# FFN tail rework: all remaining hidden tiles through the block product, a merged last down pass, and new homes for the norm scratch tiles

A Trainium2 kernel in Tile, reviewed for correctness before it was run.

## The reference

~~~python
import jax, jax.numpy as jnp
from jax import lax
import numpy as np
D_MODEL = 1024
BATCH = 1
SEQ = 1024
DEPTH = 1
GRID_W = 64
NA_HEAD_DIM = 64
NA_WIDTH = D_MODEL // 2
NA_HEADS = NA_WIDTH // NA_HEAD_DIM
NA_WIN_H = 8
NA_WIN_W = 16
GLA_HEADS = 4
GLA_KEY_WIDTH = D_MODEL // 4
GLA_VAL_WIDTH = D_MODEL // 2
GLA_DK = GLA_KEY_WIDTH // GLA_HEADS
GLA_DV = GLA_VAL_WIDTH // GLA_HEADS
GLA_GATE_RANK = 16
GLA_GATE_TAU = 16.0
GLA_CHUNK = 64
D_FF = 2816
ALPHA = (2 * DEPTH) ** 0.25
BETA = (8 * DEPTH) ** -0.25
LN_EPS = 1e-5
RMS_EPS = 1e-6
IN_SIZES = (NA_WIDTH, NA_WIDTH, NA_WIDTH,
            GLA_KEY_WIDTH, GLA_KEY_WIDTH,
            GLA_VAL_WIDTH, GLA_VAL_WIDTH,
            GLA_GATE_RANK, GLA_GATE_RANK,
            D_MODEL, D_MODEL)
N_IN = 3 * NA_WIDTH + 2 * GLA_KEY_WIDTH + 2 * GLA_VAL_WIDTH + 2 * GLA_GATE_RANK + 2 * D_MODEL
kernel_name = "hybrid_na_gla_macaron_deepnorm"
def layer_norm(x, g, b):
    xf = x.astype(jnp.float32)
    mu = jnp.mean(xf, axis=-1, keepdims=True)
    var = jnp.mean(jnp.square(xf - mu), axis=-1, keepdims=True)
    y = (xf - mu) * lax.rsqrt(var + LN_EPS)
    return (y * g + b).astype(x.dtype)
def swiglu_ffn(x, w_gate, w_up, w_down):
    return (jax.nn.silu(x @ w_gate) * (x @ w_up)) @ w_down
def split_points():
    pts, acc = [], 0
    for sz in IN_SIZES[:-1]:
        acc += sz
        pts.append(acc)
    return pts
def neighborhood_attention(q, k, v, rpb):
    b, s, h, dh = q.shape
    rows = s // GRID_W
    kh = min(NA_WIN_H, rows)
    kw = NA_WIN_W
    grid = lambda t: t.reshape(b, rows, GRID_W, h, dh).transpose(0, 3, 1, 2, 4)
    qg = grid(q) * (dh ** -0.5)
    kg, vg = grid(k), grid(v)
    cols = jnp.arange(GRID_W)
    col_start = jnp.clip(cols - kw // 2, 0, GRID_W - kw)
    col_idx = col_start[:, None] + jnp.arange(kw)[None, :]
    dc_idx = col_idx - cols[:, None] + (kw - 1)
    rpb_c = rpb[:, :, dc_idx]
    def row_block(args):
        r, q_r = args
        r_start = jnp.clip(r - kh // 2, 0, rows - kh)
        k_band = lax.dynamic_slice_in_dim(kg, r_start, kh, axis=2)
        v_band = lax.dynamic_slice_in_dim(vg, r_start, kh, axis=2)
        k_sel = k_band[:, :, :, col_idx]
        v_sel = v_band[:, :, :, col_idx]
        dr_idx = r_start + jnp.arange(kh) - r + (NA_WIN_H - 1)
        bias = jnp.take(rpb_c, dr_idx, axis=1).transpose(0, 2, 1, 3)
        scores = jnp.einsum('bhqd,bhiqjd->bhqij', q_r, k_sel).astype(jnp.float32)
        scores = scores + bias[None].astype(jnp.float32)
        p = jax.nn.softmax(scores.reshape(b, h, GRID_W, kh * kw), axis=-1)
        p = p.reshape(b, h, GRID_W, kh, kw).astype(v.dtype)
        return jnp.einsum('bhqij,bhiqjd->bhqd', p, v_sel)
    out = lax.map(row_block, (jnp.arange(rows), qg.transpose(2, 0, 1, 3, 4)))
    return out.transpose(1, 0, 3, 2, 4).reshape(b, s, h * dh)
def gla_direction(q, k, v, log_a, include_diag):
    c = q.shape[3]
    b_cum = jnp.cumsum(log_a, axis=3)
    b_last = b_cum[:, :, :, -1:, :]
    q_t = q * jnp.exp(b_cum)
    k_t = k * jnp.exp(-b_cum)
    mask = jnp.tril(jnp.ones((c, c), dtype=bool), k=0 if include_diag else -1)
    attn = jnp.where(mask, jnp.einsum('bhncd,bhnsd->bhncs', q_t, k_t), 0.0)
    o_intra = jnp.einsum('bhncs,bhnse->bhnce', attn, v)
    k_end = k * jnp.exp(b_last - b_cum)
    state_add = jnp.einsum('bhncd,bhnce->bhnde', k_end, v)
    chunk_decay = jnp.exp(b_last[:, :, :, 0, :])
    def step(state, inp):
        dec, add = inp
        return dec[..., None] * state + add, state
    init = jnp.zeros(q.shape[:2] + (q.shape[-1], v.shape[-1]), q.dtype)
    _, states = lax.scan(step, init, (jnp.moveaxis(chunk_decay, 2, 0), jnp.moveaxis(state_add, 2, 0)))
    states = jnp.moveaxis(states, 0, 2)
    o_inter = jnp.einsum('bhncd,bhnde->bhnce', q_t, states)
    return o_intra + o_inter
def gla_bidirectional(q, k, v, g_out, dec_lr_f, dec_lr_b, w_dec2, b_dec, norm_g):
    bsz, s, _ = q.shape
    n = s // GLA_CHUNK
    f32 = jnp.float32
    def chunks(t, d):
        return t.astype(f32).reshape(bsz, n, GLA_CHUNK, GLA_HEADS, d).transpose(0, 3, 1, 2, 4)
    def unchunk(t):
        return t.transpose(0, 2, 3, 1, 4).reshape(bsz, s, GLA_HEADS, GLA_DV)
    qs = q * (GLA_DK ** -0.5)
    log_a_f = jax.nn.log_sigmoid((dec_lr_f @ w_dec2[0] + b_dec[0]).astype(f32)) / GLA_GATE_TAU
    log_a_b = jax.nn.log_sigmoid((dec_lr_b @ w_dec2[1] + b_dec[1]).astype(f32)) / GLA_GATE_TAU
    o_f = gla_direction(chunks(qs, GLA_DK), chunks(k, GLA_DK), chunks(v, GLA_DV),
                        chunks(log_a_f, GLA_DK), True)
    flip = lambda t: jnp.flip(t, axis=1)
    o_b = gla_direction(chunks(flip(qs), GLA_DK), chunks(flip(k), GLA_DK), chunks(flip(v), GLA_DV),
                        chunks(flip(log_a_b), GLA_DK), False)
    o = unchunk(o_f) + jnp.flip(unchunk(o_b), axis=1)
    o = o * lax.rsqrt(jnp.mean(jnp.square(o), axis=-1, keepdims=True) + RMS_EPS) * norm_g
    o = o * jax.nn.silu(g_out.astype(f32).reshape(bsz, s, GLA_HEADS, GLA_DV))
    return o.reshape(bsz, s, GLA_VAL_WIDTH).astype(q.dtype)
def hybrid_mixer(h, w_in, na_rpb, gla_w_dec2, gla_b_dec, gla_norm_g, w_branch_na, w_branch_gla, w_out):
    b, s, _ = h.shape
    proj = h @ w_in
    na_q, na_k, na_v, g_q, g_k, g_v, g_g, dlf, dlb, gate_na, gate_gla = jnp.split(proj, split_points(), axis=-1)
    heads = lambda t: t.reshape(b, s, NA_HEADS, NA_HEAD_DIM)
    y_na = neighborhood_attention(heads(na_q), heads(na_k), heads(na_v), na_rpb) @ w_branch_na
    y_gla = gla_bidirectional(g_q, g_k, g_v, g_g, dlf, dlb, gla_w_dec2, gla_b_dec, gla_norm_g) @ w_branch_gla
    merged = jax.nn.sigmoid(gate_na) * y_na + jax.nn.sigmoid(gate_gla) * y_gla
    return merged @ w_out
def setup_inputs(seed: int = 0) -> dict:
    key = jax.random.key(seed)
    ks = jax.random.split(key, 24)
    L, D, F = DEPTH, D_MODEL, D_FF
    nrm = lambda k, shape, scale: jax.random.normal(k, shape, jnp.float32) * scale
    col_scale = jnp.concatenate([jnp.full((sz,), BETA if i in (2, 5) else 1.0, jnp.float32)
                                 for i, sz in enumerate(IN_SIZES)])
    return {
        "x": nrm(ks[0], (BATCH, SEQ, D), 1.0),
        "ffn1_w_gate": nrm(ks[1], (L, D, F), D ** -0.5),
        "ffn1_w_up": nrm(ks[2], (L, D, F), D ** -0.5),
        "ffn1_w_down": nrm(ks[3], (L, F, D), BETA * F ** -0.5),
        "ln1_g": 1.0 + nrm(ks[4], (L, D), 0.02),
        "ln1_b": nrm(ks[5], (L, D), 0.02),
        "w_in": nrm(ks[6], (L, D, N_IN), D ** -0.5) * col_scale,
        "na_rpb": nrm(ks[7], (L, NA_HEADS, 2 * NA_WIN_H - 1, 2 * NA_WIN_W - 1), 0.02),
        "gla_w_dec2": nrm(ks[8], (L, 2, GLA_GATE_RANK, GLA_KEY_WIDTH), GLA_GATE_RANK ** -0.5),
        "gla_b_dec": nrm(ks[9], (L, 2, GLA_KEY_WIDTH), 0.01),
        "gla_norm_g": 1.0 + nrm(ks[10], (L, GLA_DV), 0.02),
        "w_branch_na": nrm(ks[11], (L, NA_WIDTH, D), NA_WIDTH ** -0.5),
        "w_branch_gla": nrm(ks[12], (L, GLA_VAL_WIDTH, D), GLA_VAL_WIDTH ** -0.5),
        "w_out": nrm(ks[13], (L, D, D), BETA * D ** -0.5),
        "ln2_g": 1.0 + nrm(ks[14], (L, D), 0.02),
        "ln2_b": nrm(ks[15], (L, D), 0.02),
        "ffn2_w_gate": nrm(ks[16], (L, D, F), D ** -0.5),
        "ffn2_w_up": nrm(ks[17], (L, D, F), D ** -0.5),
        "ffn2_w_down": nrm(ks[18], (L, F, D), BETA * F ** -0.5),
        "ln3_g": 1.0 + nrm(ks[19], (L, D), 0.02),
        "ln3_b": nrm(ks[20], (L, D), 0.02),
    }
def reference(x, ffn1_w_gate, ffn1_w_up, ffn1_w_down, ln1_g, ln1_b, w_in, na_rpb, gla_w_dec2,
              gla_b_dec, gla_norm_g, w_branch_na, w_branch_gla, w_out, ln2_g, ln2_b,
              ffn2_w_gate, ffn2_w_up, ffn2_w_down, ln3_g, ln3_b):
    for l in range(DEPTH):
        x = layer_norm(ALPHA * x + 0.5 * swiglu_ffn(x, ffn1_w_gate[l], ffn1_w_up[l], ffn1_w_down[l]),
                       ln1_g[l], ln1_b[l])
        x = layer_norm(ALPHA * x + hybrid_mixer(x, w_in[l], na_rpb[l], gla_w_dec2[l], gla_b_dec[l],
                                                gla_norm_g[l], w_branch_na[l], w_branch_gla[l], w_out[l]),
                       ln2_g[l], ln2_b[l])
        x = layer_norm(ALPHA * x + 0.5 * swiglu_ffn(x, ffn2_w_gate[l], ffn2_w_up[l], ffn2_w_down[l]),
                       ln3_g[l], ln3_b[l])
    return x
_drawn_inputs = setup_inputs
def setup_inputs(seed=0):
    import zlib
    import numpy as np
    out = dict(_drawn_inputs(seed))
    spreads = {}
    factors = {'ln1_g': 2.734,
     'na_rpb': 200.0,
     'gla_w_dec2': 3.431,
     'gla_b_dec': 50.86,
     'gla_norm_g': 21.801,
     'ln2_g': 2.842,
     'ln2_b': 2.844,
     'ln3_g': 22.753,
     'ln3_b': 23.683,
     'ln1_b': 3.271}
    for name, (base, spread) in spreads.items():
        noise = np.random.default_rng([zlib.crc32(name.encode()), seed]).standard_normal(out[name].shape)
        drawn = base * np.exp(spread * noise) if base else spread * noise
        out[name] = __import__('jax').numpy.asarray(drawn.astype(out[name].dtype))
    for name, factor in factors.items():
        out[name] = (out[name] * factor).astype(out[name].dtype)
    return out
~~~

## The kernel before

This version passed the check below.

Parts that the change does not touch are left out, as marked.

~~~python
from contextlib import ExitStack
import numpy as np
import concourse.bass as bass
import concourse.tile as tile
from concourse import mybir
from concourse._compat import with_exitstack
F32 = mybir.dt.float32
F32R = mybir.dt.float32r
BF16 = mybir.dt.bfloat16
U32 = mybir.dt.uint32
AF = mybir.ActivationFunctionType
ALU = mybir.AluOpType
AX = mybir.AxisListType
PSUM = bass.MemoryType.PSUM
DRAM = bass.MemoryType.DRAM
P = 128
D = 1024
S = 1024
KD = D // P
HF = 512
FT = 22
BLOCKS = ((0, 6), (6, 6), (12, 6), (18, 4))
ALPHA = float(np.float32(2.0 ** 0.25))
LN_EPS = 1e-5
RMS_EPS = 1e-6
NEG = -1.0e30
HOIST = 100
WARM = 15
GLA_D0 = 6.0
GLA_T0 = 23.7
GLA_DT = 31.1
GLA_OUT = (21.4, 30.7, 30.7, 42.7)
NA_T0 = 3.3
FIRST = (1, 2, 4, 8)
STEP = 0.65
LAGS_A = (5.0, 9.5, 8.0, 2.0)
LAGS_B = (2.6, 5.5, 4.7, 1.3)
LAGS_3A = (5.0, 8.0, 9.2, 1.7)
LAGS_3B = (5.0, 7.0, 5.7, 0.2)
GAP_3A = 2.0
# ... lines 41 to 43 left out
LN_POOL = (1, 2, 3, 5)
COL0 = (0, 8, 24, 40)
COLW = (24, 32, 32, 24)
BOFF = (0, 288, 288, 672)
NBIAS = 960
@with_exitstack
def hybrid_layer(ctx, tc, xT, wg1, wu1, wd1, wg2, wu2, wd2, wcol, wnv, wgv, wdl, wgate,
                 wbr, wout, lnp, bias, dec2, bdec, ng, ident_d, masks_d, ln3, outT, outN):
    nc = tc.nc
    ln_lags = {(0, 0): (LAGS_A, 2.0), (0, 1): (LAGS_B, 0.0),
               (2, 0): (LAGS_3A, GAP_3A), (2, 1): (LAGS_3B, GAP_3B)}
    def pool(stack, name, bufs=1, space=None):
        kw = dict(name=name, bufs=bufs)
        if space is not None:
            kw["space"] = space
        if space is not DRAM:
            kw["reuse_waits"] = "tile"
        return stack.enter_context(tc.tile_pool(**kw))
    cpool = pool(ctx, "cpool")
    xpool = pool(ctx, "xpool", 32)
    apool = pool(ctx, "apool", 16)
    wpool = pool(ctx, "wpool", 4)
    lp = pool(ctx, "lp")
    dense = pool(ctx, "dense", 4, PSUM)
    aux = pool(ctx, "aux", 1, PSUM)
    PE = mybir.EngineType.PE
# ... lines 70 to 74 left out
    def const(shape, dt, src, name):
        t = cpool.tile(shape, dt, tag=name, name=name)
        nc.sync.dma_start(t, src)
        return t
    def load_w(src, n, resident=False, ahead=HOIST):
        raw = wpool.tile([P, n], F32, tag="raw", name=nm("raw"), bufs=2)
        if resident:
            wh, wl = xpool.tile([P, n], F32R, tag="x", name=nm("wh")), \
                xpool.tile([P, n], F32R, tag="x", name=nm("wl"))
        else:
            wh = wpool.tile([P, n], F32R, tag="wh", name=nm("wh"))
            wl = wpool.tile([P, n], F32R, tag="wl", name=nm("wl"))
        with tc.high_priority(offset=ahead):
            nc.sync.dma_start(raw, src)
            nc.scalar.activation(wh, raw, AF.Copy)
            nc.vector.tensor_tensor(wl, raw, wh.bitcast(F32), ALU.subtract)
        return wh, wl
    def mm_steps(ps, w, rhs):
        wh, wl = w
        m = ps.shape[0]
        n = len(rhs)
        for k in range(n):
            xh, xl = rhs[k]
            a = wh[:, k * m:(k + 1) * m]
            nc.tensor.matmul(ps, a, xh, start=k == 0, stop=False)
            nc.tensor.matmul(ps, a, xl, start=False, stop=False)
            nc.tensor.matmul(ps, wl[:, k * m:(k + 1) * m], xh, start=False, stop=k == n - 1)
            yield STEP * ps.shape[-1] / HF
    def dps(shape=(P, HF)):
        return dense.tile(list(shape), F32, tag="d", name=nm("d"))
    def split(src, hi, lo):
        nc.scalar.activation(hi, src, AF.Copy)
        nc.vector.tensor_tensor(lo, src, hi.bitcast(F32), ALU.subtract)
    def xtile(s):
        return xpool.tile([P, HF], F32R, tag="x", name=nm(s))
    def atile(dt=F32):
        return apool.tile([P, HF], dt, tag="a", name=nm("a"))
    x = [[None, None] for _ in range(KD)]
    xr = [[None, None] for _ in range(KD)]
    def load_x(k, h):
        raw = atile()
        nc.sync.dma_start(raw, xT[k, :, h * HF:(h + 1) * HF])
        hi, lo = xtile("xh"), xtile("xl")
        split(raw, hi, lo)
        x[k][h] = (hi, lo)
        xr[k][h] = raw
    wz = cpool.tile([P, HF], BF16, tag="wz", name="wz")
    nc.vector.memset(wz, 1.0)
    pz = aux.tile([P, HF], F32, tag="o", name="pz", bufs=1)
    for _ in range(WARM):
        nc.tensor.matmul(pz, wz[:, :P], wz, start=True, stop=True)
    raw = wpool.tile([P, D], F32, tag="raw", name=nm("raw"), bufs=2)
    first = [wpool.tile([P, D], F32R, tag=t, name=nm(t)) for t in ("wh", "wl")]
    c0 = 0
    for c1 in FIRST:
        w = slice(c0 * P, c1 * P)
        nc.sync.dma_start(raw[:, w], wg1[0, :, w])
        split(raw[:, w], first[0][:, w], first[1][:, w])
        for k in range(c0, c1):
            load_x(k, 0)
        c0 = c1
    first = (tuple(first), load_w(wu1[0], D, ahead=0))
    for k in range(KD):
        load_x(k, 1)
    ident = const([P, P], F32, ident_d, "ident")
    lnt = const([P, 48], F32, lnp, "lnp")
    ones = cpool.tile([P, P], F32, tag="ones", name="ones")
    nc.gpsimd.memset(ones, 1.0)
    ones_r = cpool.tile([P, P], F32R, tag="ones_r", name="ones_r")
# ... lines 144 to 146 left out
    def at(delay, fn):
        uid[0] += 1
        pending.append((clock[0] + delay, uid[0], fn))
        pending.sort(key=lambda e: e[:2])
    def run(*streams):
        for st_ in streams:
            for cost in st_:
                clock[0] += cost
                while pending and pending[0][0] <= clock[0]:
                    pending.pop(0)[2]()
    def flush():
        while pending:
            clock[0] = max(clock[0], pending[0][0])
            pending.pop(0)[2]()
    def hoist():
        return tc.high_priority(offset=HOIST)
    class Norm:
        def __init__(self, n, idx, eps, sums, tmp, sink, lags, gap=0.0):
            self.z, self.n, self.g0, self.eps = [], n, idx * 16, eps
            self.sums, self.tmp_, self.sink, self.lags, self.gap = sums, tmp, sink, lags, gap
            self.pc = None
            self.done = 0
        def tmp(self, dt=F32):
            return self.tmp_(dt)[:, :self.n]
        def pst(self, tag, bufs=1):
            return aux.tile([P, HF], F32, tag=tag, name=nm("pl"), bufs=bufs)[:, :self.n]
        def add(self, z):
            self.z.append(z)
            d = len(self.z) - 1
            if d == 0:
                self.s = self.sums()[:, :self.n]
                self.q = self.sums()[:, :self.n]
            elif d == 1:
                nc.vector.tensor_tensor(self.s, self.z[0], z, ALU.add)
            elif d < 4:
                nc.vector.tensor_tensor(self.s, self.s, z, ALU.add)
                if d == 3:
                    self.sr = self.tmp(F32R)
                    nc.scalar.activation(self.sr, self.s, AF.Copy)
                    at(self.lags[0], self.shift)
            if self.pc is not None:
                self.centre()
        def shift(self):
            self.pc = self.pst("o")
            nc.tensor.matmul(self.pc, ones_r, self.sr, start=True, stop=True)
            nc.vector.scalar_tensor_tensor(self.s, self.pc, -4.0 / 512, self.s, ALU.mult, ALU.add)
            self.centre()
        def centre(self):
            while self.done < len(self.z):
                d, z = self.done, self.z[self.done]
                nc.vector.scalar_tensor_tensor(z, self.pc, -1.0 / 512, z, ALU.mult, ALU.add)
                if d == 0:
                    nc.scalar.activation(self.q, z, AF.Square)
                else:
                    sq = self.tmp()
                    nc.scalar.activation(sq, z, AF.Square)
                    (nc.gpsimd if d in LN_POOL else nc.vector).tensor_tensor(
                        self.q, self.q, sq, ALU.add)
                if d > 3:
                    nc.vector.tensor_tensor(self.s, self.s, z, ALU.add)
                self.done += 1
            if self.done == KD:
                at(self.lags[1], self.stats)
        def stats(self):
            with hoist():
                self.stats_()
        def stats_(self):
            nt4 = self.n // P
            sm = lp.tile([P, 8, 4], F32, tag="ln_sm", name=nm("ln_sm"), bufs=1)
            dl, ve, sd, r0, t1, r, ex, dl2 = (sm[:, i, :nt4] for i in range(8))
            for src, dst, tag in ((self.s, dl, "pt"), (self.q, ex, "o")):
                st = self.pst(tag)
                for t in range(nt4):
                    nc.tensor.transpose(st[:, t * P:(t + 1) * P], src[:, t * P:(t + 1) * P],
                                        ident)
                nc.vector.tensor_reduce(dst, st.rearrange("p (t e) -> p t e", e=P), axis=AX.X,
                                        op=ALU.add)
                if dst is dl:
                    nc.vector.tensor_scalar(dl2, dl, 2.0 / D, None, ALU.mult)
                    nc.vector.tensor_scalar(dl, dl, 1.0 / D, None, ALU.mult)
                    nc.vector.tensor_tensor(t1, dl, dl, ALU.mult)
# ... lines 228 to 235 left out
            for eng, v in ((nc.vector, None), (nc.gpsimd, dl2)):
                dg = self.sums()[:, :self.n]
                for t in range(nt4):
                    eng.tensor_scalar(dg[:, t * P:(t + 1) * P], ident, r[:, t:t + 1],
                                      2.0 if v is None else v[:, t:t + 1], ALU.mult, ALU.mult)
                self.dg.append(dg)
            at(self.lags[2], self.scale)
        def spread(self, i):
            n = self.n
            if n == HF:
                ps = self.pst("s", 2)
            elif i == 0:
                self.both = aux.tile([P, HF], F32, tag="s", name=nm("pl"), bufs=2)
                ps = self.both[:, :n]
            else:
                ps = self.both[:, n:2 * n]
            nc.tensor.matmul(ps, ones, self.dg[i], start=True, stop=True)
            if i == 0:
                self.pr = [ps]
            else:
                self.pr.append(ps)
        def scale(self):
            self.spread(0)
            at(self.lags[3], self.scale2)
        def scale2(self):
            self.spread(1)
            for d in range(KD):
                if self.gap:
                    at(d * self.gap, lambda d=d: self.apply(d))
                else:
                    self.apply(d)
        def apply(self, d):
            z, g = self.z[d], self.g0 + d
            nc.vector.tensor_tensor(z, z, self.pr[0], ALU.mult)
            nc.vector.tensor_tensor(z, z, self.pr[1], ALU.subtract)
            nc.scalar.activation(z, z, AF.Identity, scale=lnt[:, g:g + 1],
                                 bias=lnt[:, g + 8:g + 9])
            self.sink(d, z)
    class TokenNorm:
        def __init__(self, eps, tmp, alloc, gb):
            self.z, self.eps, self.tmp_, self.gb = [], eps, tmp, gb
            self.w = [alloc() for _ in range(4)]
            sm = lp.tile([P, 8, 4], F32, tag="ln_sm", name=nm("ln_sm"), bufs=1)
            (self.s0, self.q0, self.s1, self.q1, self.nc, self.mean, self.e, self.ve, self.sd,
             self.r0, self.r, self.dl) = (sm[:, i // 2, 2 * (i % 2):2 * (i % 2) + 2]
                                         for i in range(12))
        def add(self, z):
            self.z.append(z)
            if len(self.z) == KD - 2:
                self.part(0, [aux.tile([P, HF], F32, tag=t, name=nm("tz"), bufs=1)
                              for t in ("pt", "o")])
            elif len(self.z) == KD:
                with hoist():
                    self.finish()
        def part(self, i, ps):
            for d in range(4):
                for t in range(2):
                    nc.tensor.transpose(ps[t][:, d * P:(d + 1) * P],
                                        self.z[4 * i + d][:, t * P:(t + 1) * P], ident)
            s, q = ((self.s0, self.q0), (self.s1, self.q1))[i]
# ... lines 296 to 302 left out
            if i == 0:
                self.ps = [ps]
                nc.vector.tensor_scalar(self.e, q, 0.25 / D, self.eps / 4, ALU.mult, ALU.add)
            else:
                self.ps.append(ps)
        def finish(self):
            self.part(1, [dps() for _ in range(2)])
            V, dl, e = nc.vector, self.dl, self.e
            V.tensor_tensor(self.mean, self.s0, self.s1, ALU.add)
# ... lines 312 to 320 left out
            V.reciprocal(self.r, self.sd)
        def apply(self):
            for i in range(4):
                t, c = i % 2, i // 2
                nc.vector.scalar_tensor_tensor(self.w[i], self.ps[c][t], self.mean[:, t:t + 1],
                                               self.gb[c], ALU.subtract, ALU.mult)
            for i in range(4):
                t, c = i % 2, i // 2
                w = self.w[i]
                if i == 1:
                    nc.scalar.activation(w, w, AF.Copy, scale=self.r[:, t:t + 1])
                    nc.gpsimd.tensor_tensor(w, w, self.gb[2 + c], ALU.add)
                else:
                    nc.vector.scalar_tensor_tensor(w, w, self.r[:, t:t + 1], self.gb[2 + c],
                                                   ALU.mult, ALU.add)
                nc.sync.dma_start(outN[t * P:(t + 1) * P, c * HF:(c + 1) * HF], w)
    def to_x(xn, h):
        def sink(d, y):
            hi, lo = xtile("xh"), xtile("xl")
            nc.scalar.activation(hi, y, AF.Copy)
            nc.gpsimd.tensor_tensor(lo, y, hi.bitcast(F32), ALU.subtract)
            xn[d][h] = (hi, lo)
        return sink
    def tagged(pl, tags, bufs):
        c = [0]
        def alloc(dt=F32):
            c[0] += 1
            t = tags[c[0] % len(tags)]
            return pl.tile([P, HF], dt, tag=t, name=nm(t), bufs=bufs)
        return alloc
    def stage():
        return lp.tile([P, HF], F32, tag="sl", name=nm("sl"), bufs=2)
    class Ffn:
        def __init__(self, stack, x, xr, hs, wg, wu, wd, idx):
            self.x, self.xr, self.hs, self.wg, self.wu, self.wd = x, xr, hs, wg, wu, wd
            self.idx = idx
            self.hp = pool(stack, "hp", 14)
            self.T = [[None] * 4 for _ in range(4)]
            self.acc = [[None, None] for _ in range(KD)]
            self.ht = [[None, None] for _ in range(FT)]
            self.sums = tagged(self.hp, ("hh", "hl"), 14)
            self.tmp = tagged(self.hp, ("hr",), 7)
        def sr(self):
            return self.hp.tile([P, HF], F32, tag="sr", name=nm("sr"), bufs=4)
        def hpair(self):
            return (self.hp.tile([P, HF], F32R, tag="hh", name=nm("hh")),
                    self.hp.tile([P, HF], F32R, tag="hl", name=nm("hl")))
        def sums_of(self, i):
            b11, b12 = self.xr[i]
            b21, b22 = self.xr[i + 4]
            t1, t2, t3, t4 = (self.sr() for _ in range(4))
            outs = [self.hpair(), self.hpair()]
            nc.vector.tensor_tensor(t1, b12, b11, ALU.subtract)
# ... lines 374 to 381 left out
            for n in range(4):
                self.T[n][i] = outs[n]
        def glu(self, f, ws, h, c0=0, cn=HF, spill=False):
            cs = slice(c0, c0 + cn)
            rhs = [(a[:, cs], b[:, cs]) for a, b in (self.x[k][h] for k in range(KD))]
            pg = dps()[:, :cn]
            yield from mm_steps(pg, ws[0], rhs)
            pu = dps()[:, :cn]
            yield from mm_steps(pu, ws[1], rhs)
            with hoist():
                sl = stage()[:, :cn]
                nc.scalar.activation(sl, pg, AF.Silu)
                hr = self.tmp()[:, :cn]
                nc.vector.tensor_tensor(hr, pu, sl, ALU.mult)
            if spill:
                nc.sync.dma_start(self.hs[f, :, h * HF:(h + 1) * HF], hr)
                return
            if c0 == 0:
                self.ht[f][h] = self.hpair()
            hi, lo = self.ht[f][h]
            split(hr, hi[:, cs], lo[:, cs])
        def gate_up(self, f):
            return load_w(self.wg[f], D), load_w(self.wu[f], D)
        def factors(self, f):
            rg = wpool.tile([P, D], F32, tag="raw", name=nm("raw"), bufs=2)
            ru = wpool.tile([P, D], F32, tag="raw", name=nm("raw"), bufs=2)
            c = wpool.tile([P, D], F32R, tag="wh", name=nm("wh")), \
                wpool.tile([P, D], F32R, tag="wl", name=nm("wl"))
            e = wpool.tile([P, D], F32R, tag="wh", name=nm("wh")), \
                wpool.tile([P, D], F32R, tag="wl", name=nm("wl"))
            lo, hi = slice(0, HF), slice(HF, D)
            with tc.high_priority(offset=HOIST):
                nc.sync.dma_start(rg, self.wg[f])
                nc.sync.dma_start(ru, self.wu[f])
                split(rg, *c)
                s1, s2, s3, s4 = (self.sr() for _ in range(4))
                p1, p2, p4 = (self.hpair() for _ in range(3))
                nc.vector.tensor_tensor(s1, ru[:, lo], ru[:, hi], ALU.add)
                split(s1, *p1)
                nc.vector.tensor_tensor(s2, s1, rg[:, lo], ALU.subtract)
                split(s2, *p2)
                split(ru[:, hi], *(t[:, lo] for t in e))
                nc.vector.tensor_tensor(s4, rg[:, hi], s2, ALU.subtract)
                split(s4, *p4)
                nc.vector.tensor_tensor(s3, rg[:, lo], ru[:, lo], ALU.subtract)
                split(s3, *(t[:, hi] for t in e))
            part = lambda w, sl_: tuple(t[:, sl_] for t in w)
            return dict(a11=part(c, lo), a12=part(c, hi), a22=part(e, lo), s3=part(e, hi),
                        s1=p1, s2=p2, s4=p4)
        def product(self, ps, w, rhs, first=False):
            wh, wl = w
            for k in range(4):
                xh, xl = rhs[k]
                a = wh[:, k * P:(k + 1) * P]
                sg = dict(skip_group_check=not first)
                nc.tensor.matmul(ps, a, xh, start=first and k == 0, stop=False, **sg)
                nc.tensor.matmul(ps, a, xl, start=False, stop=False, **sg)
                nc.tensor.matmul(ps, wl[:, k * P:(k + 1) * P], xh, start=False, stop=k == 3,
                                 **sg)
                yield STEP
        def blocks(self, fs):
            x, T = self.x, self.T
# ... lines 444 to 446 left out
            for f in [*fs, None]:
                if f is not None:
                    w = self.factors(f)
                    X = dps()
                    yield from self.product(X, w["a11"], b11, True)
                    s1 = self.tmp()
                    with hoist():
                        nc.scalar.activation(s1, X, AF.Copy)
                    Y = dps()
                    yield from self.product(Y, w["a12"], b21, True)
                    with hoist():
                        nc.vector.tensor_tensor(s1, Y, s1, ALU.add)
                        nc.scalar.activation(s1, s1, AF.Silu)
                if prev:
                    g, pX, p1, p2, p5, pw = prev
                    yield from self.product(pX, pw["s3"], T[2])
                    with hoist():
                        nc.vector.tensor_tensor(p5, pX, p5, ALU.add)
                        nc.vector.tensor_tensor(p2, p2, p5, ALU.mult)
                    nc.sync.dma_start(self.hs[g, :, HF:], p2)
                if f is not None:
                    Z = dps()
                    yield from self.product(Z, w["s1"], T[0], True)
                    s5 = self.tmp()
                    with hoist():
                        nc.scalar.activation(s5, Z, AF.Copy)
                    yield from self.product(X, w["s2"], T[1])
                    s2 = self.tmp()
                    with hoist():
                        nc.scalar.activation(s2, X, AF.Copy)
                if prev:
                    yield from self.product(pX, pw["a22"], T[3])
                    with hoist():
                        nc.vector.tensor_tensor(p1, pX, p1, ALU.mult)
                    nc.sync.dma_start(self.hs[g, :, :HF], p1)
                if f is not None:
                    yield from self.product(Z, w["s4"], b22)
                    with hoist():
                        nc.vector.tensor_tensor(s2, Z, s2, ALU.add)
                        nc.scalar.activation(s2, s2, AF.Silu)
                    prev = f, X, s1, s2, s5, w
        def down(self, b, d, w, h, c0=0, cn=HF):
            f0, n = BLOCKS[b]
            ps = dps()[:, :cn]
            yield from mm_steps(ps, w, [(a[:, c0:c0 + cn], b[:, c0:c0 + cn]) for a, b in
                                        (self.ht[f][h] for f in range(f0, f0 + n))])
            x = self.x
            with hoist():
                if b == 0:
                    a = self.acc[d][h] = atile()
                    nc.vector.scalar_tensor_tensor(a, x[d][h][0].bitcast(F32), 2 * ALPHA, ps,
                                                   ALU.mult, ALU.add)
                    nc.vector.scalar_tensor_tensor(a, x[d][h][1].bitcast(F32), 2 * ALPHA, a,
                                                   ALU.mult, ALU.add)
                else:
                    a = self.acc[d][h][:, c0:c0 + cn]
                    nc.vector.tensor_tensor(a, a, ps, ALU.add)
        def fetch(self, f, halves=(0, 1)):
            for h in halves:
                raw = self.tmp()
                self.ht[f][h] = self.hpair()
                with tc.high_priority(offset=HOIST):
                    nc.sync.dma_start(raw, self.hs[f, :, h * HF:(h + 1) * HF])
                    split(raw, *self.ht[f][h])
        def down_block(self, b):
            f0, n = BLOCKS[b]
            for hs in ((0,), (1,)) if b == 0 else ((0, 1),):
                for f in range(f0, f0 + n):
                    self.fetch(f, hs)
            step = 2 if b == 0 else 1
            for d in range(0, KD, step):
                ws = [load_w(self.wd[e, :, f0 * P:(f0 + n) * P], n * P)
                      for e in range(d, d + step)]
                for h in range(2):
                    for e, w in enumerate(ws):
                        run(self.down(b, d + e, w, h))
        def go(self, first, parts, sink_of):
            head = 2
            w2 = []
            for f in (0, 1):
                ws = first if f == 0 and first else self.gate_up(f)
                run(self.glu(f, ws, 0, spill=True))
                w2.append(ws)
            for f in (0, 1):
                run(self.glu(f, w2[f], 1, spill=True))
            for i in range(4):
                self.sums_of(i)
            last = len(BLOCKS) - 1
            f0, n = BLOCKS[last]
            run(self.blocks(range(head, f0 + 1)))
            for b in range(last):
                self.down_block(b)
            self.fetch(f0)
            for f in range(f0 + 1, f0 + n):
                run(self.glu(f, self.gate_up(f), 0))
            run(self.glu(f0 + 1, self.gate_up(f0 + 1), 1))
            wr = [load_w(self.wd[d, :, f0 * P:(f0 + n) * P], n * P, True) for d in range(KD)]
            ws = {}
            idx, acc, tmp, sums = self.idx, self.acc, self.tmp, self.sums
            for h, c0, cn in parts:
                if h == 1:
                    for f in range(f0 + 2, f0 + n):
                        ws[f] = self.gate_up(f) if c0 == 0 else ws[f]
                        run(self.glu(f, ws[f], 1, c0, cn))
                if c0:
                    ln = TokenNorm(4 * LN_EPS, tmp, sums, gb)
                    nc.scalar.activation(ln.sd[:, 0:1], ones[:, 0:1], AF.Sqrt)
                    for d in range(KD):
                        run(self.down(last, d, wr[d], h, c0, cn))
                        ln.add(acc[d][h][:, c0:c0 + cn])
                    ln.apply()
                    continue
                if cn < HF:
                    gb = [sums() for _ in range(4)]
                    for i, t in enumerate(gb):
                        nc.sync.dma_start(t, ln3[0:1, i * HF:(i + 1) * HF]
                                          .to_broadcast([P, HF]))
                lags, gap = ln_lags[idx, h]
                ln = Norm(cn, idx, 4 * LN_EPS, sums, tmp, sink_of(h, c0, cn), lags, gap)
                for d in range(KD):
                    run(self.down(last, d, wr[d], h, c0, cn))
                    ln.add(acc[d][h][:, c0:c0 + cn])
    region = tc.manual_schedule(engines={PE})
    region.__enter__()
    x1 = [[None, None] for _ in range(KD)]
    ffn1 = ExitStack()
    hid = dram.tile([FT, P, S], F32, tag="hid", name="hid")
    Ffn(ffn1, x, xr, hid, wg1, wu1, wd1, 0).go(first, ((0, 0, HF), (1, 0, HF)),
                                              lambda h, c0, cn: to_x(x1, h))
    vscr = dram.tile([S, HF], F32, tag="vscr", name="vscr")
    gqk = dram.tile([4, P, S], F32, tag="gqk", name="gqk")
    gv = dram.tile([8, P, HF], F32, tag="gv", name="gv")
    gos = dram.tile([4, P, S], F32, tag="gos", name="gos")
    m1s = dram.tile([KD, P, S], F32, tag="m1s", name="m1s")
    dls = dram.tile([32, S], F32, tag="dls", name="dls")
    def tok_major(w_d, dst):
        wq = [load_w(w_d[i], 1024) for i in range(4)]
        for t in range(8):
            h, c = t // 4, (t % 4) * P
            ps = dps()
            for k in range(KD):
                xh, xl = x1[k][h]
                wh, wl = wq[k // 2]
                o = (k % 2) * HF
                a, b = xh[:, c:c + P], xl[:, c:c + P]
                nc.tensor.matmul(ps, a, wh[:, o:o + HF], start=k == 0, stop=False)
                nc.tensor.matmul(ps, a, wl[:, o:o + HF], start=False, stop=False)
                nc.tensor.matmul(ps, b, wh[:, o:o + HF], start=False, stop=k == KD - 1)
                yield STEP
            sb = stage()
            nc.scalar.activation(sb, ps, AF.Copy)
            nc.sync.dma_start(dst(t), sb)
    def spill(src, m, dst, scale=1.0):
        w = load_w(src, KD * m)
        for h in range(2):
            ps = dps((m, HF))
            yield from mm_steps(ps, w, x1h[h])
            sb = stage()
            nc.scalar.activation(sb[:m], ps, AF.Copy, scale=scale)
            nc.sync.dma_start(dst[:, h * HF:(h + 1) * HF], sb[:m])
    run(tok_major(wnv, lambda t: vscr[t * P:(t + 1) * P, :]))
    assert not pending
    ffn1.close()
    x1h = [[x1[k][h] for k in range(KD)] for h in range(2)]
    def decay_rank():
        raw = wpool.tile([P, KD, 32], F32, tag="raw", name=nm("raw"), bufs=2)
        nc.sync.dma_start(raw, wdl)
        w = wpool.tile([P, KD, 64], F32R, tag="wh", name=nm("wh"))
        nc.scalar.activation(w[:, :, 0:32], raw, AF.Copy)
        nc.vector.tensor_tensor(w[:, :, 32:64], raw, w[:, :, 0:32].bitcast(F32), ALU.subtract)
        for h in range(2):
            ps = dps((64, HF))
            for k in range(KD):
                xh, xl = x1[k][h]
                if k:
                    nc.tensor.matmul(ps[0:32], w[:, k - 1, 0:32], x1[k - 1][h][1], start=False,
                                     stop=False)
                if k == KD - 1:
                    nc.tensor.matmul(ps[0:32], w[:, k, 0:32], xl, start=False, stop=False)
                nc.tensor.matmul(ps, w[:, k], xh, start=k == 0, stop=k == KD - 1)
                yield STEP * 2 / 3
            sb = stage()
            nc.scalar.activation(sb[0:32], ps[32:64], AF.Copy)
# ... lines 630 to 634 left out
    o_na = [[None, None] for _ in range(4)]
    blk = lambda t: t.rearrange("p (r b c) -> p b r c", r=8, b=4)
    unblk = lambda t: t.rearrange("p (b r c) -> p r b c", r=8, b=4)
    grid = lambda t: t.rearrange("p (r c) -> p r c", c=64)
    pair = {}
    def qk_pair(p):
        wq = load_w(wcol[p], D)
        wk = load_w(wcol[4 + p], D)
        k2 = [npool.tile([P, S], F32R, tag="k2", name=nm("k2"), bufs=4) for _ in range(2)]
        kl = npool.tile([P, S], F32R, tag="kl", name=nm("kl"), bufs=2)
        vp = npool.tile([P, 16, P], F32, tag="vp", name=nm("vp"), bufs=2)
# ... lines 646 to 652 left out
        for h in range(2):
# ... lines 654 to 657 left out
            for hh in range(2):
                a, o = slice(64 * hh, 64 * hh + 64), slice(64 - 64 * hh, 128 - 64 * hh)
                t = npool.tile([P, HF], F32R, tag="q2", name=nm("q2"), bufs=4)
# ... lines 661 to 675 left out
    def na_scores(i):
# ... lines 677 to 680 left out
        if hh == 0 and b != 2:
            bt = npool.tile([P, 2, 384], F32, tag="bt", name=nm("bt"), bufs=2)
# ... lines 683 to 689 left out
        s = aux.tile([P, 384], F32, tag="s", name=nm("s"), bufs=2)
# ... lines 691 to 694 left out
        e = npool.tile([P, 384], F32, tag="e", name=nm("e"), bufs=3)
        sm = npool.tile([P, 4], F32, tag="sm", name=nm("sm"), bufs=4)
# ... lines 697 to 703 left out
    def na_transpose(i):
        w = COLW[(i // 2) % 4]
        e = na_e.pop(i)
        pt = aux.tile([P, 384], F32, tag="pt", name=nm("pt"), bufs=1)
# ... lines 708 to 710 left out
        et = npool.tile([P, 384], F32, tag="et", name=nm("et"), bufs=3)
        nc.scalar.activation(et[:4 * w], pt[:4 * w], AF.Copy)
        na_t[i] = et
    def na_values(i):
# ... lines 715 to 718 left out
        if i % 8 == 1:
            na_o[0] = aux.tile([P, HF], F32, tag="o", name=nm("po"), bufs=1)
# ... lines 721 to 756 left out
    dec2r = gp.tile([96, 4, P], F32, tag="sq", name="dec2r")
    nc.sync.dma_start(dec2r, dec2)
    dec2t = gp.tile([96, 4, P], F32R, tag="dec2", name="dec2t")
    nc.scalar.activation(dec2t, dec2r, AF.Copy)
    nc.vector.tensor_tensor(dec2t[64:96], dec2r[64:96], dec2t[64:96].bitcast(F32), ALU.subtract)
    bdect = gp.tile([P, 4], F32, tag="bdec", name="bdect")
    nc.sync.dma_start(bdect, bdec)
    ngt = gp.tile([P, 1], F32, tag="ng", name="ngt")
    nc.sync.dma_start(ngt, ng)
    masks = gp.tile([P, 2, P], U32, tag="masks", name="masks")
    nc.sync.dma_start(masks, masks_d)
    rmask = gp.tile([P, S], F32, tag="rmask", name="rmask")
    nc.gpsimd.memset(rmask, 1.0)
    nc.gpsimd.memset(rmask.rearrange("p (n c) -> p n c", c=64)[:, :, 0:1], 0.0)
    az = [gp.tile([P, HF], F32, tag=f"az{i}", name=f"az{i}") for i in range(2)]
    for t in az:
        nc.gpsimd.memset(t, 0.0)
    dlT = gp.tile([96, S], F32R, tag="dlT", name="dlT")
    for h, tag in enumerate(("on", "gst")):
        hs = slice(h * HF, (h + 1) * HF)
        dlr = gp.tile([32, HF], F32, tag=tag, name=nm("dlr"))
# ... lines 778 to 783 left out
    def t4(tag):
        return gp.tile([P, S], F32, tag=tag, name=nm(tag))
    def gla_decay(hd):
        H = heads[hd]
# ... lines 788 to 792 left out
        v = gp.tile([P, 8, P], F32, tag="gvt", name=nm("gvt"))
        nc.sync.dma_start(v, gv[:, :, hd * P:(hd + 1) * P].rearrange("t p e -> p t e"))
        z, nl = t4("gz"), t4("gn")
        for h in range(2):
            hs = slice(h * HF, (h + 1) * HF)
            ps = aux.tile([P, HF], F32, tag="s", name=nm("zs"), bufs=2)
# ... lines 799 to 807 left out
        bl = gp.tile([P, 16], F32, tag="bl", name=nm("bl"))
        nc.vector.tensor_copy(bl[0:64], ch(nl)[0:64, :, 63])
        nc.vector.tensor_copy(bl[64:128], ch(nl)[64:128, :, 0])
        dec = gp.tile([P, 16], F32, tag="dec", name=nm("dec"))
# ... lines 812 to 821 left out
        ket = gp.tile([P, 8, P], F32, tag="ket", name=nm("ket"))
        st = gp.tile([P, 16, P], F32, tag="st", name=nm("st"))
# ... lines 824 to 826 left out
    def gla_ktrans(hd, h):
        H = heads[hd]
        ps = aux.tile([P, HF], F32, tag="pt", name=nm("kps"), bufs=1)
# ... lines 830 to 834 left out
    def gla_state(hd, j, c):
        H = heads[hd]
        st, dec, a = H["st"], H["dec"], slice(64 * c, 64 * c + 64)
        ps = aux.tile([P, 4, P], F32, tag="s", name=nm("sadd"), bufs=2)
# ... lines 839 to 854 left out
    def gla_attn(hd, h, i):
        H = heads[hd]
        a = slice(64 * i, 64 * i + 64)
        ps = aux.tile([P, HF], F32, tag="s", name=nm("att"), bufs=2)
# ... lines 859 to 865 left out
    def gla_out(hd, h):
        H = heads[hd]
        po = aux.tile([P, HF], F32, tag="o", name=nm("go"), bufs=1)
# ... lines 869 to 878 left out
    def gla_rms(hd, po):
        sq = gp.tile([P, HF], F32, tag="sq", name=nm("sq"))
        nc.scalar.activation(sq, po, AF.Square)
        ss = gp.tile([P, 4, 4], F32, tag="ss", name=nm("ss"), bufs=2)
# ... lines 883 to 891 left out
        on = gp.tile([P, 4, P], F32, tag="on", name=nm("on"))
# ... lines 893 to 895 left out
    def gla_otrans(hd, h):
        on = heads[hd]["on"]
        pt = aux.tile([P, HF], F32, tag="pt", name=nm("opt"), bufs=1)
        for t in range(4):
            nc.tensor.transpose(pt[:, t * P:(t + 1) * P], on[:, t], ident)
        sb = gp.tile([P, HF], F32, tag="gst", name=nm("gst"))
        nc.scalar.activation(sb, pt, AF.Copy, scale=ngt[:, 0:1])
        nc.sync.dma_start(gos[hd, :, h * HF:(h + 1) * HF], sb)
    def gate_na(j):
        wga = load_w(wgate[j], D)
        wb = load_w(wbr[0, j], HF)
        for h in range(2):
            pg = dps()
            yield from mm_steps(pg, wga, x1h[h])
            sb = lp.tile([P, HF], F32, tag="hr", name=nm("m1"), bufs=1)
# ... lines 911 to 916 left out
    def out_gate(i):
        w = load_w(wcol[12 + i], D)
        for h in range(2):
            ps = dps()
            yield from mm_steps(ps, w, x1h[h])
            og_in = lp.tile([P, HF], F32, tag="hr", name=nm("ld"), bufs=1)
# ... lines 923 to 950 left out
    def merge(j):
        wga = load_w(wgate[KD + j], D)
        wb = load_w(wbr[1, j], HF)
        for h in range(2):
            m1 = lp.tile([P, HF], F32, tag="hr", name=nm("ld"), bufs=1)
# ... lines 956 to 964 left out
            hi = mp.tile([P, HF], F32R, tag="mh", name=nm("mh"))
            lo = mp.tile([P, HF], F32R, tag="ml", name=nm("ml"))
# ... lines 967 to 995 left out
    mrg.close()
    def to_out(h, c0, cn):
        def sink(d, y):
            nc.sync.dma_start(outT[d, :, h * HF + c0:h * HF + c0 + cn], y)
# ... lines 1000 to 1067 left out
def kernel(**inputs):
# ... lines 1069 to 1073 left out
    for name, a in _layout(inputs).items():
        arrays[f"in_{name}"] = a
        args[name] = nc.dram_tensor(f"in_{name}", a.shape, mybir.dt.from_np(a.dtype),
                                    kind="ExternalInput").ap()
    n = HF // 2
    out = [nc.dram_tensor(name, shape, F32, kind="ExternalOutput").ap()
# ... lines 1080 to 1086 left out
~~~

## The change

The change sends every hidden tile from 2 to 21 through the seven-product block scheme and spills it to `hs`, so no direct `glu` remains in the tail. The last two down blocks are merged into one ten-tile accumulation, `finish`, run once per output tile and part. The weights of tiles 18 to 21 stay resident, and those of tiles 12 to 17 are reloaded per part. Norm sums move to the idle `sr` slots, the token norm's wide tiles move to freed `x` slots, `ln_sm` gets a second buffer, and the warm-up uses more but narrower matmuls.

~~~diff
--- before.py
+++ after.py
@@ -18,15 +18,16 @@
 S = 1024
 KD = D // P
 HF = 512
 FT = 22
-BLOCKS = ((0, 6), (6, 6), (12, 6), (18, 4))
+BLOCKS = ((0, 6), (6, 6))
+LAST = ((12, 6), (18, 4))
 ALPHA = float(np.float32(2.0 ** 0.25))
 LN_EPS = 1e-5
 RMS_EPS = 1e-6
 NEG = -1.0e30
 HOIST = 100
-WARM = 15
+WARM = 30
 GLA_D0 = 6.0
 GLA_T0 = 23.7
 GLA_DT = 31.1
 GLA_OUT = (21.4, 30.7, 30.7, 42.7)
@@ -117,13 +118,13 @@
         hi, lo = xtile("xh"), xtile("xl")
         split(raw, hi, lo)
         x[k][h] = (hi, lo)
         xr[k][h] = raw
-    wz = cpool.tile([P, HF], BF16, tag="wz", name="wz")
+    wz = cpool.tile([P, HF // 2], BF16, tag="wz", name="wz")
     nc.vector.memset(wz, 1.0)
     pz = aux.tile([P, HF], F32, tag="o", name="pz", bufs=1)
     for _ in range(WARM):
-        nc.tensor.matmul(pz, wz[:, :P], wz, start=True, stop=True)
+        nc.tensor.matmul(pz[:, :HF // 2], wz[:, :P], wz, start=True, stop=True)
     raw = wpool.tile([P, D], F32, tag="raw", name=nm("raw"), bufs=2)
     first = [wpool.tile([P, D], F32R, tag=t, name=nm(t)) for t in ("wh", "wl")]
     c0 = 0
     for c1 in FIRST:
@@ -211,9 +212,9 @@
             with hoist():
                 self.stats_()
         def stats_(self):
             nt4 = self.n // P
-            sm = lp.tile([P, 8, 4], F32, tag="ln_sm", name=nm("ln_sm"), bufs=1)
+            sm = lp.tile([P, 8, 4], F32, tag="ln_sm", name=nm("ln_sm"), bufs=2)
             dl, ve, sd, r0, t1, r, ex, dl2 = (sm[:, i, :nt4] for i in range(8))
             for src, dst, tag in ((self.s, dl, "pt"), (self.q, ex, "o")):
                 st = self.pst(tag)
                 for t in range(nt4):
@@ -274,9 +275,9 @@
     class TokenNorm:
         def __init__(self, eps, tmp, alloc, gb):
             self.z, self.eps, self.tmp_, self.gb = [], eps, tmp, gb
             self.w = [alloc() for _ in range(4)]
-            sm = lp.tile([P, 8, 4], F32, tag="ln_sm", name=nm("ln_sm"), bufs=1)
+            sm = lp.tile([P, 8, 4], F32, tag="ln_sm", name=nm("ln_sm"), bufs=2)
             (self.s0, self.q0, self.s1, self.q1, self.nc, self.mean, self.e, self.ve, self.sd,
              self.r0, self.r, self.dl) = (sm[:, i // 2, 2 * (i % 2):2 * (i % 2) + 2]
                                          for i in range(12))
         def add(self, z):
@@ -357,9 +358,8 @@
             self.hp = pool(stack, "hp", 14)
             self.T = [[None] * 4 for _ in range(4)]
             self.acc = [[None, None] for _ in range(KD)]
             self.ht = [[None, None] for _ in range(FT)]
-            self.sums = tagged(self.hp, ("hh", "hl"), 14)
             self.tmp = tagged(self.hp, ("hr",), 7)
         def sr(self):
             return self.hp.tile([P, HF], F32, tag="sr", name=nm("sr"), bufs=4)
         def hpair(self):
@@ -500,8 +500,23 @@
                                                    ALU.mult, ALU.add)
                 else:
                     a = self.acc[d][h][:, c0:c0 + cn]
                     nc.vector.tensor_tensor(a, a, ps, ALU.add)
+        def finish(self, d, ws, h, c0, cn):
+            cs = slice(c0, c0 + cn)
+            ps = dps()[:, :cn]
+            todo = [(w, i, f0 + i) for w, (f0, n) in zip(ws, LAST) for i in range(n)]
+            for j, ((wh, wl), i, f) in enumerate(todo):
+                hi, lo = self.ht[f][h]
+                a = wh[:, i * P:(i + 1) * P]
+                nc.tensor.matmul(ps, a, hi[:, cs], start=j == 0, stop=False)
+                nc.tensor.matmul(ps, a, lo[:, cs], start=False, stop=False)
+                nc.tensor.matmul(ps, wl[:, i * P:(i + 1) * P], hi[:, cs], start=False,
+                                 stop=j == len(todo) - 1)
+                yield STEP * cn / HF
+            a = self.acc[d][h][:, cs]
+            with hoist():
+                nc.vector.tensor_tensor(a, a, ps, ALU.add)
         def fetch(self, f, halves=(0, 1)):
             for h in halves:
                 raw = self.tmp()
                 self.ht[f][h] = self.hpair()
@@ -530,43 +545,39 @@
             for f in (0, 1):
                 run(self.glu(f, w2[f], 1, spill=True))
             for i in range(4):
                 self.sums_of(i)
-            last = len(BLOCKS) - 1
-            f0, n = BLOCKS[last]
-            run(self.blocks(range(head, f0 + 1)))
-            for b in range(last):
+            run(self.blocks(range(head, FT)))
+            for b in range(len(BLOCKS)):
                 self.down_block(b)
-            self.fetch(f0)
-            for f in range(f0 + 1, f0 + n):
-                run(self.glu(f, self.gate_up(f), 0))
-            run(self.glu(f0 + 1, self.gate_up(f0 + 1), 1))
-            wr = [load_w(self.wd[d, :, f0 * P:(f0 + n) * P], n * P, True) for d in range(KD)]
-            ws = {}
-            idx, acc, tmp, sums = self.idx, self.acc, self.tmp, self.sums
+            (f2, n2), (f3, n3) = LAST
+            wr = [None] * KD
+            idx, acc, tmp = self.idx, self.acc, self.tmp
+            sums = tagged(self.hp, ("sr",), 4)
+            dead = lambda dt=F32: xpool.tile([P, HF], dt, tag="x", name=nm("dead"))
             for h, c0, cn in parts:
-                if h == 1:
-                    for f in range(f0 + 2, f0 + n):
-                        ws[f] = self.gate_up(f) if c0 == 0 else ws[f]
-                        run(self.glu(f, ws[f], 1, c0, cn))
+                if c0 == 0:
+                    for f in range(f2, f3 + n3):
+                        self.fetch(f, (h,))
                 if c0:
-                    ln = TokenNorm(4 * LN_EPS, tmp, sums, gb)
+                    ln = TokenNorm(4 * LN_EPS, tmp, dead, gb)
                     nc.scalar.activation(ln.sd[:, 0:1], ones[:, 0:1], AF.Sqrt)
-                    for d in range(KD):
-                        run(self.down(last, d, wr[d], h, c0, cn))
-                        ln.add(acc[d][h][:, c0:c0 + cn])
-                    ln.apply()
-                    continue
-                if cn < HF:
-                    gb = [sums() for _ in range(4)]
+                else:
+                    lags, gap = ln_lags[idx, h]
+                    ln = Norm(cn, idx, 4 * LN_EPS, sums, tmp, sink_of(h, c0, cn), lags, gap)
+                if c0 == 0 and cn < HF:
+                    gb = [dead() for _ in range(4)]
                     for i, t in enumerate(gb):
                         nc.sync.dma_start(t, ln3[0:1, i * HF:(i + 1) * HF]
                                           .to_broadcast([P, HF]))
-                lags, gap = ln_lags[idx, h]
-                ln = Norm(cn, idx, 4 * LN_EPS, sums, tmp, sink_of(h, c0, cn), lags, gap)
                 for d in range(KD):
-                    run(self.down(last, d, wr[d], h, c0, cn))
+                    w = load_w(self.wd[d, :, f2 * P:(f2 + n2) * P], n2 * P)
+                    if wr[d] is None:
+                        wr[d] = load_w(self.wd[d, :, f3 * P:(f3 + n3) * P], n3 * P, True)
+                    run(self.finish(d, (w, wr[d]), h, c0, cn))
                     ln.add(acc[d][h][:, c0:c0 + cn])
+                if c0:
+                    ln.apply()
     region = tc.manual_schedule(engines={PE})
     region.__enter__()
     x1 = [[None, None] for _ in range(KD)]
     ffn1 = ExitStack()
~~~

## The check

The check is the build for the chip, then a run in the instruction-level simulator with its race detector on. The run must end, and the outputs must be finite and agree with the reference within bounds. The ways it can end:

A. it passes
B. a data race: two accesses to the same memory (SBUF, PSUM or DRAM) that nothing orders, a PSUM bank conflict among them
C. a semaphore race: a wait that different increments can meet, or an increment or clear that is not ordered with a wait and can change what the wait sees
D. deadlock or hang: instructions wait on each other for ever, whether the build finds the cycle, the simulator stops, or the run times out
E. NaN or inf turns up in an output or on the way
F. wrong values: finite, but they differ from the reference by more than the check allows
G. a read of memory that was never written or still holds another tile's data, or an access out of bounds
H. the build refuses the kernel: no space, an operand or instruction that the hardware rules do not allow, or a check of the builder such as low-precision accumulation
I. the chip stops the program with an error

## The review, before the run

Slots are the main risk. A slot deadlock at the build needs a first write whose slot is freed only by later code, so each tag is counted in code order.

**`x`, 32 slots, first FFN.** `x` fills all 32. Its last readers are `blocks` and the residual in `down` at `b == 0`, so all are free after `down_block(0)`.
- `wr` takes 16 slots during half 0, and `to_x` takes 16 for half 0 while the last `wr` tiles are live. That is at most 32.
- Half 1's sink runs inside `tok_major`, after the last `finish` has read `wr`, so those 16 slots are free.

**`x`, last FFN.** 16 for `wr`, 4 for `gb` and 4 for `w` make 24. Safe.

**`sr`, 4 slots.** Each `Norm` needs `s`, `q` and two `dg`, and two norms overlap. `finish` costs 10 × 0.65 = 6.5 for a full half and 3.25 for 256 columns.
- First FFN, from the end of half 0: `stats` fires at 9.5, inside `d = 1`. The next norm's `s` is first written at 13. The old `s` and `q` die in the transposes before `dg` is written. At most three are live after that.
- Last FFN: the second norm's `s` is written at 6.5, before `stats` at 8.0, so three are live. The `dg` pair then replaces the dead `s` and `q`. The new `q` comes at 13 + 5 = 18, after the first spread at 17.2. Never above four.

**`ln_sm`.** The `Sqrt` preload into `ln.sd` first-writes the token norm's tile at 26. The part-two norm's `stats` comes at 33, so both are live. One buffer would have cycled; `bufs=2` covers it, since the first norm's tile is dead by then.

**`hh`/`hl`, 14 slots.** 12 are live in each down block and 10 per half in the tail. Half 0's pairs have their last read in `finish` for `d = 7`, before half 1's fetch needs more than the 4 spare. The 256-column third part reuses `ht[f][1]`, because fetching is guarded by `c0 == 0`.

**`hr`, 7 slots.** Fetch raws die at `split`. The first norm's squares all precede the next fetch in code.

**PSUM.**
- `o`: `pc` of the second norm lives from 18 to 26, `stats` uses it at 33, and `TokenNorm.part(0)` takes it at 26 + 19.5 = 45.5.
- `pt`: used only by stats and then `part`.
- `s`: the first norm's last apply is at 32.9; the next spread is at 38.7.
- `d`: one per `finish`, plus two held by the token norm, of four.
- Each `finish` group opens with `j == 0` and closes on the last third matmul.

**Trace-time order.** `tok_major` unpacks `x1[k][1]` after 4 × 8 × 0.65 = 20.8. Half 1's sink fires at 5.5 + 4.7 + 1.3 = 11.5. Half 0's ends at 33.5 of 52. `assert not pending` holds.

**Coverage and indices.** Tiles 0–5, 6–11, 12–17 and 18–21 give all 22. `hid` holds `FT` tiles. Tiles 0 and 1 are spilled by `glu`, the rest by `blocks`, whose trailing `None` trip drains tile 21. `todo` pairs `w` with 12–17 and `wr[d]` with 18–21 at column `i * P`. `wr` is 512 wide, which fits an `x` slot.

**DRAM order.** Spill and fetch both go through the tracked DRAM tile.

**Space.** `wz` gives back 512 bytes per partition, and the extra `ln_sm` takes 128.

**Warm-up.** It writes half of `pz`, which no shown line reads.

**Numerics.** Three more hidden tiles use a scheme that 17 already used, with the same hi/lo splits. Any drift should be tiny.

Least trust: the exact fit of 32 in `x` and the `sr` overlap, then omitted lines that might name the removed `self.sums` or rely on four `BLOCKS`. The uniform `wg[f]` and `wd[d]` indexing argues against the latter.

Chances: A 88%, B 1%, C 1%, D 4%, E 1%, F 2%, G 1%, H 2%, I 0%.

Forecast: A

## The result

The version passed the check. It also gave the right result on a Trainium2 chip.

## An earlier try

An earlier version of this change deadlocked:

~~~text
DeadlockException: Deadlock detected!
Tile ln_sm_3241_16493 (needed by I-16497, InstTensorReduce from kernel.py::223) is waiting for a slot of tag 'ln_sm' of pool 'lp' (bufs=1); all of that tag's slots are held by ln_sm_3228_16390.
If the tiles on a line above must be live at the same time, raise bufs= for their tag or give some of them another tag.
  line 1092, in kernel: with tile.TileContext(nc) as tc:
~~~

From that version to this one:

~~~diff
--- before.py
+++ after.py
@@ -20,19 +20,19 @@
 HF = 512
 FT = 22
 BLOCKS = ((0, 6), (6, 6))
 LAST = ((12, 6), (18, 4))
 ALPHA = float(np.float32(2.0 ** 0.25))
 LN_EPS = 1e-5
 RMS_EPS = 1e-6
 NEG = -1.0e30
 HOIST = 100
-WARM = 15
+WARM = 30
 GLA_D0 = 6.0
 GLA_T0 = 23.7
 GLA_DT = 31.1
 GLA_OUT = (21.4, 30.7, 30.7, 42.7)
 NA_T0 = 3.3
 FIRST = (1, 2, 4, 8)
 STEP = 0.65
 LAGS_A = (5.0, 9.5, 8.0, 2.0)
 LAGS_B = (2.6, 5.5, 4.7, 1.3)
@@ -113,23 +113,23 @@
     x = [[None, None] for _ in range(KD)]
     xr = [[None, None] for _ in range(KD)]
     def load_x(k, h):
         raw = atile()
         nc.sync.dma_start(raw, xT[k, :, h * HF:(h + 1) * HF])
         hi, lo = xtile("xh"), xtile("xl")
         split(raw, hi, lo)
         x[k][h] = (hi, lo)
         xr[k][h] = raw
-    wz = cpool.tile([P, HF], BF16, tag="wz", name="wz")
+    wz = cpool.tile([P, HF // 2], BF16, tag="wz", name="wz")
     nc.vector.memset(wz, 1.0)
     pz = aux.tile([P, HF], F32, tag="o", name="pz", bufs=1)
     for _ in range(WARM):
-        nc.tensor.matmul(pz, wz[:, :P], wz, start=True, stop=True)
+        nc.tensor.matmul(pz[:, :HF // 2], wz[:, :P], wz, start=True, stop=True)
     raw = wpool.tile([P, D], F32, tag="raw", name=nm("raw"), bufs=2)
     first = [wpool.tile([P, D], F32R, tag=t, name=nm(t)) for t in ("wh", "wl")]
     c0 = 0
     for c1 in FIRST:
         w = slice(c0 * P, c1 * P)
         nc.sync.dma_start(raw[:, w], wg1[0, :, w])
         split(raw[:, w], first[0][:, w], first[1][:, w])
         for k in range(c0, c1):
             load_x(k, 0)
@@ -207,19 +207,19 @@
                     nc.vector.tensor_tensor(self.s, self.s, z, ALU.add)
                 self.done += 1
             if self.done == KD:
                 at(self.lags[1], self.stats)
         def stats(self):
             with hoist():
                 self.stats_()
         def stats_(self):
             nt4 = self.n // P
-            sm = lp.tile([P, 8, 4], F32, tag="ln_sm", name=nm("ln_sm"), bufs=1)
+            sm = lp.tile([P, 8, 4], F32, tag="ln_sm", name=nm("ln_sm"), bufs=2)
             dl, ve, sd, r0, t1, r, ex, dl2 = (sm[:, i, :nt4] for i in range(8))
             for src, dst, tag in ((self.s, dl, "pt"), (self.q, ex, "o")):
                 st = self.pst(tag)
                 for t in range(nt4):
                     nc.tensor.transpose(st[:, t * P:(t + 1) * P], src[:, t * P:(t + 1) * P],
                                         ident)
                 nc.vector.tensor_reduce(dst, st.rearrange("p (t e) -> p t e", e=P), axis=AX.X,
                                         op=ALU.add)
                 if dst is dl:
@@ -270,19 +270,19 @@
             nc.vector.tensor_tensor(z, z, self.pr[0], ALU.mult)
             nc.vector.tensor_tensor(z, z, self.pr[1], ALU.subtract)
             nc.scalar.activation(z, z, AF.Identity, scale=lnt[:, g:g + 1],
                                  bias=lnt[:, g + 8:g + 9])
             self.sink(d, z)
     class TokenNorm:
         def __init__(self, eps, tmp, alloc, gb):
             self.z, self.eps, self.tmp_, self.gb = [], eps, tmp, gb
             self.w = [alloc() for _ in range(4)]
-            sm = lp.tile([P, 8, 4], F32, tag="ln_sm", name=nm("ln_sm"), bufs=1)
+            sm = lp.tile([P, 8, 4], F32, tag="ln_sm", name=nm("ln_sm"), bufs=2)
             (self.s0, self.q0, self.s1, self.q1, self.nc, self.mean, self.e, self.ve, self.sd,
              self.r0, self.r, self.dl) = (sm[:, i // 2, 2 * (i % 2):2 * (i % 2) + 2]
                                          for i in range(12))
         def add(self, z):
             self.z.append(z)
             if len(self.z) == KD - 2:
                 self.part(0, [aux.tile([P, HF], F32, tag=t, name=nm("tz"), bufs=1)
                               for t in ("pt", "o")])
             elif len(self.z) == KD:
~~~

## Which parts matter

Each of these was run through the same check:

- the change without its part at lines 125 to 215 (from `nc.tensor.matmul(pz, wz[:, :P], wz, start=True, stop=True)`) of the kernel before: was refused by the build ("AssertionError: matmul output free dimension mismatch: expected 256 (rhs free dimension), but got 512 /   line 1093, in kernel: hybrid_layer(tc, outT=out[0], outN=out[1], **args) /   line 126, in hybrid_layer: nc.tensor.matmul(pz, wz[:, :P], wz, start=True, stop=True)")
- the change without its part at lines 278 to 278 (from `sm = lp.tile([P, 8, 4], F32, tag="ln_sm", name=nm("ln_sm"), bufs=1)`) of the kernel before: was refused by the build ("AssertionError: In a pool, same tags must have the same bufs, align_bytes and offset, but bufs 1 != 2 or align_bytes 32 != 32 or offset None != None for ln_sm /   line 1093, in kernel: hybrid_layer(tc, outT=out[0], outN=out[1], **args) /   line 1014, in hybrid_layer: second[0].go(None, ((0, 0, HF), (1, 0, HF // 2), (1, HF // 2, HF // 2)), to_out)")

## Why

The version passed the check and ran correctly on the chip. The riskiest places were slot counts.

**`ln_sm`.** The earlier try decides this one. It had `bufs=1` and deadlocked, with a tile needed by an `InstTensorReduce` at line 223 of that version. That reduce is the one in `stats_`, so the waiter is a `Norm`.

The code order in the last layer norm gives the holder:
- Part two has eight `finish` calls of 10 × 0.325 = 3.25, so it ends at 26. Its `stats` is put off by `LAGS_3B[1]` = 7.0, to 33.
- Part three starts at 26 and at once issues `nc.scalar.activation(ln.sd[:, 0:1], ones[:, 0:1], AF.Sqrt)`. That is the first write of the token norm's `ln_sm` tile, so it takes the slot first.
- The reduce in `stats_` comes later in the code and waits for that slot.
- The token norm frees the slot only after `apply`, later still. Its `part(0)` needs the single `pt` slot, and `stats_` already holds that slot with the transposes which the waiting reduce must read.

That closes the cycle. The message gives the holder only as a tile name; that it is the token norm's tile is a reading of the code. A `Norm` tile as holder would not close a cycle, since the shown uses of `sm` end inside `stats_`.

One buffer was enough before the change because part three began with two `glu` calls. Each cost 16 × 0.325 = 5.2, so 10.4 passed before the `Sqrt` line and `stats` fired at 7.0 inside them. Removing those calls reversed the order of the two first writes. With `bufs=2` both tiles can live together.

The earlier try also lacked the narrower `wz` and `WARM = 30`. They touch neither that tag nor the cycle, but the runs do not separate them from the `bufs` change.

**`sr`.** `sums = tagged(self.hp, ("sr",), 4)` serves overlapping norms. In the last FFN the second norm writes `s` at 6.5, before the first norm's `stats` at 8.0, which makes three live tiles. The two `dg` tiles then replace the transposed `s` and `q`. The new `q` comes at 18, after the first spread at 17.2. Four slots cover this.

**`x`.** In the first FFN, `wr` takes 16 of 32 slots during half 0, and half 0's `to_x` fills 16 more during half 1, while the last `wr` tiles are still live. Half 1's sink runs in `tok_major`, after the last `finish`. Keeping tiles 12 to 17 resident as well would have asked for more than 32 at once (not run).

**PSUM accumulation.** `finish` keeps one group per output tile: `start=j == 0`, with `j` running over all ten tiles. Each `dps()` tile is a full 2 KiB bank. On a chip, restarting at `i == 0` for the second weight tile would have dropped the first six products (not run). On the Trainium skill's page "PSUM — Partial Sum Buffer", a first matmul clears the written-bits of the bank and then overwrites.

**Coverage.** `BLOCKS` and `LAST` name tiles 0 to 21 once each, and `blocks(range(head, FT))` spills 2 to 21.

The two left-out runs show only that lines must change together. The build refused a 256-wide `wz` against a 512-wide `pz`, and it refused mixed `bufs` for one tag. Neither tests the new tail. No run tries another lag, another `sr` count or fewer `x` slots, so their margins rest on counting.

## On a chip

One question on a chip is whether PSUM written-bits left by an earlier kernel could leak into a sum. The Trainium skill's page "PSUM — Partial Sum Buffer" says they persist on the chip, and the code opens each `finish` group with `start=j == 0`. This version also gave the right result on a Trainium2 chip, which is the only chip evidence shown.

## The review in hindsight

The forecast was right. The deciding step was the `ln_sm` paragraph: it put the `Sqrt` preload at 26 and the part-two `stats` at 33, said "One buffer would have cycled", and credited `bufs=2`. The earlier try, which had one buffer, deadlocked on that tag.

The step is terse. It does not say what closes the cycle, namely the single `pt` slot that `stats_` holds until its reduce has run and that `TokenNorm.part(0)` needs. It also does not say why one buffer served the old code: two `glu` calls costing 10.4 let `stats` fire before the preload. Neither omission changes the answer.

The remaining doubt, that omitted lines might name `self.sums` or rely on four `BLOCKS`, was fair with the lines left out. The pass closes it.

## What to carry to other kernels

When work is removed from between two phases, recompute when each delayed callback fires, because first writes of tiles that share a tag can change order. Here removing two `glu` calls put a one-instruction preload ahead of a delayed reduce, and a tag with one buffer deadlocked in the earlier try. When two tiles of a tag may overlap, list first write and last use of each in code order, and change `bufs` at every place in that pool that uses the tag, since the build refuses mixed values for one tag of a pool.
